# A change to a kernel

A Trainium2 kernel in raw Bass. Each change is traced through the code before it is run; then its result is given, and at the end why.

## The inputs

From the reference program:

~~~python
D_MODEL = 1024
BATCH = 1
SEQ = 128
DEPTH = 2
DEC_BATCH = 1
DEC_SEQ = 128
PAST_LEN = 128
GRID_W = 64
N_EVEN = (DEPTH + 1) // 2
N_ODD = DEPTH // 2
HEAD_DIM = 64
NAT_HEADS = 8
NAT_WIN_H = 8
NAT_WIN_W = 16
DIFF_HEADS = 4
NAT_WIDTH = NAT_HEADS * HEAD_DIM
DIFF_WIDTH = DIFF_HEADS * 2 * HEAD_DIM
EVEN_IN = 3 * NAT_WIDTH + 3 * DIFF_WIDTH
EVEN_OUT = NAT_WIDTH + DIFF_WIDTH
ROPE_THETA = 10000.0
Q_BLOCK = 128
DN_HEADS = 8
DN_DK = 128
DN_DV = 128
DN_QK_WIDTH = DN_HEADS * DN_DK
DN_WIDTH = DN_HEADS * DN_DV
DN_CONV_CH = 2 * DN_QK_WIDTH + DN_WIDTH
DN_CONV = 3
DN_CHUNK = 64
ODD_IN = DN_CONV_CH + 4 * DN_HEADS + DN_WIDTH
N_EXPERTS = 16
N_GROUPS = 4
EXPERTS_PER_GROUP = N_EXPERTS // N_GROUPS
TOP_K = 2
EXPERT_FF = 512
ALPHA = (2 * DEPTH) ** 0.25
BETA = (8 * DEPTH) ** -0.25
EPS = 1e-5
kernel_name = 'nat_diffattn_deltanet_moe_diffusion_step'
F32 = jnp.float32
~~~

The reference program's inputs, by name, type and shape:

~~~text
x_prompt: float32 [1, 128, 1024]
x_sample: float32 [1, 128, 1024]
cache_nat_k: float32 [1, 1, 128, 8, 64]
cache_nat_v: float32 [1, 1, 128, 8, 64]
cache_diff_k: float32 [1, 1, 128, 4, 2, 64]
cache_diff_v: float32 [1, 1, 128, 4, 128]
state_delta: float32 [1, 1, 2, 8, 128, 128]
c: float32 [1, 1024]
c_ctx: float32 [1024]
w_in_even: float32 [1, 1024, 3072]
w_out_even: float32 [1, 1024, 1024]
nat_bias: float32 [1, 8, 15, 31]
diff_lam: float32 [1, 4, 64]
diff_subln: float32 [1, 128]
w_in_odd: float32 [1, 1024, 4128]
conv_odd: float32 [1, 3, 3072]
a_log_odd: float32 [1, 2, 8]
dt_bias_odd: float32 [1, 2, 8]
onorm_odd: float32 [1, 128]
w_out_odd: float32 [1, 1024, 1024]
ada_w: float32 [2, 1024, 6144]
ada_b: float32 [2, 6144]
ln_g: float32 [2, 2, 1024]
ln_b: float32 [2, 2, 1024]
router_w: float32 [1024, 16]
router_b: float32 [16]
moe_wg: float32 [2, 16, 1024, 512]
moe_wu: float32 [2, 16, 1024, 512]
moe_wd: float32 [2, 16, 512, 1024]
~~~

## The kernel

This version passes the check below. Parts that the changes do not touch are left out, as marked.

~~~python
from contextlib import ExitStack
import math
import concourse.bass as bass
from concourse import mybir
P = 128
D = 1024
KC = D // P
T = 256
SLOT = 4096
RING = 6
DEPTH = 2
N_EXP = 16
FF = 512
FC = FF // P
HEADS = 8
EIN0, EOUT0, MOE0, OIN0, OOUT0, MOE1, N_SLOTS = 4, 19, 24, 72, 86, 90, 138
ADA_SLOTS = (list(range(4)) + [EIN0 + 2 * q + 1 for q in range(6)] + [EIN0 + 12 + q for q in range(3)]
# ... lines 18 to 29 stand in the diff
LEVELS = 7
BIG = 1e30
F32 = mybir.dt.float32
ALU = mybir.AluOpType
ACT = mybir.ActivationFunctionType
AX = mybir.AxisListType.X
CONST_W = {}
# ... lines 37 to 43 stand in the diff
EVEN_W = {"rope_c": (0, 64), "rope_s": (64, 128), "window": (128, 256)}
PARAM_W = {}
_at = 0
for _n, _w in (("cond", KC * 32), ("fold", 16), ("ada_b", 192), ("ln_g", 4 * 16), ("ln_b", 4 * 16), ("router", KC * 32),
               ("router_b", 16), ("subln", 1), ("onorm", 1), ("conv", 24 * 3), ("a_log", 16),
# ... lines 49 to 52 left out
def build_program(nc, slots, x_t, consts, even_consts, params, nat_kc, nat_vc, diff_kc, diff_vc, nat_bias, lam_in, state0,
                  y_out, nk_out, nv_out, dk_out, dv_out, st_out):
    ctx = ExitStack()
    with ctx:
        def sb(name, shape):
            return ctx.enter_context(nc.sbuf_tensor(name, shape, F32))
        ring = sb("ring", [P, RING, SLOT])
        res = sb("res", [P, KC, T])
        act_t = sb("act_t", [P, KC, T])
# ... lines 62 to 66 left out
        flags = ctx.enter_context(nc.sbuf_tensor("flags", [P, 3, N_EXP], mybir.dt.int32))
        rstd = sb("rstd", [P, T])[:, :]
        bank = [ctx.enter_context(nc.psum_tensor(f"bank{i}", [P, 512], F32)) for i in range(8)]
        def c_(name):
            a, b = CONST_W[name]
            return cst[:, a:b]
# ... lines 73 to 78 left out
        ident = c_("ident")
        sems = {}
        def S(name):
            if name not in sems:
                sems[name] = ctx.enter_context(nc.semaphore(name))
            return sems[name]
        slot_full = [S(f"slot_full{k}") for k in range(RING)]
        slot_free = [S(f"slot_free{k}") for k in range(RING)]
# ... lines 87 to 121 left out
        def ar(n, reset=False):
            if reset:
                a_at[0] = 0
            a_at[0] += n
            assert a_at[0] <= 17408, a_at[0]
            return arena[:, a_at[0] - n:a_at[0]]
        qkv = ar(6144, True).rearrange("p (s n) -> p s n", s=2)
        heads_t = ar(4096).rearrange("p (w s c n) -> p w s c n", w=4, s=2, c=4)
        nkc = ar(512).rearrange("p (c n) -> p c n", c=4)
        nvc = ar(512)
        dkc = ar(512).rearrange("p (c n) -> p c n", c=4)
        dvc = ar(512)
        bias = ar(1024).rearrange("p (h n) -> p h n", h=8)
        probs = ar(1024).rearrange("p (b j n) -> p b j n", b=2, j=2)
        probs_t = ar(1024).rearrange("p (b j n) -> p b j n", b=2, j=2)
        o_tok = ar(2048).rearrange("p (s n) -> p s n", s=2)
# ... lines 138 to 140 left out
        rope_2 = probs.rearrange("p b j n -> p (b j n)")[:, 512:1024]
        o_sq = qkv[:, 0, 0:1024]
        xg = ar(KC * SLOTS_PAD, True).rearrange("p (c n) -> p c n", c=KC)
        h_tok = ar(2048).rearrange("p (s n) -> p s n", s=2)
        sel = ar(1280).rearrange("p (s n) -> p s n", s=2)
# ... lines 146 to 154 stand in the diff
        pick = ar(256).rearrange("p (s n) -> p s n", s=2)
        s_le, s_perm, s_tmp = (ar(256).rearrange("p (k e) -> p k e", k=16) for _ in range(3))
        s_two = ar(512).rearrange("p (k e) -> p k e", e=16)
        cnt, s_key, s_at, s_off = ar(16), ar(16), ar(16), ar(16)
        s_first, rank_r, gate_r, rank_far = ar(32), ar(32), ar(32), ar(32)
        s_eff, s_lean = ar(16), ar(2)
        logit_t = ar(256)
        y_tok = arena[:, 0:2048].rearrange("p (s n) -> p s n", s=2)
        dqkv = ar(6144, True).rearrange("p (s n) -> p s n", s=2)
        dgate = ar(2048).rearrange("p (s n) -> p s n", s=2)
        qk_t = ar(4096).rearrange("p (w s h n) -> p w s h n", w=2, s=2, h=HEADS)
        work_at = a_at[0]
        zpad = ar(3 * 260).rearrange("p (b s n) -> p b s n", b=3, s=2)
        conv_o = ar(3 * 256).rearrange("p (b s n) -> p b s n", b=3, s=2)
        square = ar(256).rearrange("p (s n) -> p s n", s=2)
        a_at[0] = work_at
        sets = [{}, {}]
        for n in ("X", "XT", "LT", "LM", "Y"):
            for w in sets:
                w[n] = ar(512).rearrange("p (h n) -> p h n", h=4)
# ... lines 175 to 182 left out
        def bcast(ap, n):
            return ap.unsqueeze(2).to_broadcast([ap.shape[0], ap.shape[1], n])
# ... lines 185 to 202 left out
        def at_ring(n0, off=0):
            return (n0 + off) % RING, (n0 + off) // RING
        def wait_slot(eng, n0, off=0, turns=None):
            k, t = at_ring(n0, off)
            if turns is None:
                eng.wait_ge(slot_full[k], 16 * (t + 1))
            else:
                eng.wait_ge(slot_full[k], turns * 16 + 16 * (t + 1))
            return k
        def ada_rows(pe, job, bk, stored=None):
            k, t = at_ring(ADA_SLOTS[job])
            pe.wait_ge(slot_full[k], 16 * (t + 1))
            if job >= 1:
                pe.wait_ge(S("ada_stored"), job if stored is None else stored)
            w = ring[:, k, :].rearrange("p (c n) -> p c n", c=KC)
            for c in range(KC):
                j = c % 4
                last = pe.matmul(bk[32 * j:32 * j + 32, :], p_("cond")[:, 32 * c:32 * c + 32], w[:, c, :],
                                 start=(c < 4), stop=(c >= 4))
            last.then_inc(S("ada_rows"), 1)
        def ada_copy(act, job, bk):
            act.wait_ge(S("ada_rows"), job + 1)
            act.activation(ada_rowbuf[:, job % 2, :], bk[:, :], ACT.Copy).then_inc(S("ada_copied"), 1)
            act.sem_inc(slot_free[at_ring(ADA_SLOTS[job])[0]], 1)
        def ada_columns(pe, job, bk):
            pe.wait_ge(S("ada_copied"), job + 1)
            for m in range(4):
                last = pe.matmul(bk[:, 2 * m:2 * m + 2], ada_rowbuf[:, job % 2, m * P:(m + 1) * P], p_("fold")[:, 0:2],
                                 start=True, stop=True)
            last.then_inc(S("ada_sums"), 1)
        def ada_store(dve, job, bk):
            dve.wait_ge(S("ada_sums"), job + 1)
            sl = slice(8 * job, 8 * job + 8)
            dve.tensor_tensor(mod[:, sl], bk[:, 0:8], p_("ada_b")[:, sl], ALU.add).then_inc(S("ada_stored"), 1)
# ... lines 237 to 246 left out
        def ln_pe(pe, site):
            for half, (name, src) in enumerate((("ln_mean", res), ("ln_var", act_t))):
                for c in range(KC):
# ... lines 250 to 253 left out
                    last = pe.matmul(bank[LN_BANKS[site][half]][:, 0:T], c_("mean"), src[:, c, :], start=(c == 0), stop=(c == KC - 1))
# ... lines 255 to 286 left out
        def ln_dve(dve, ch, site):
            dve.wait_ge(S("ln_mean"), site + 1)
            banks = [bank[b][:, 0:T] for b in LN_BANKS[site]]
            halves = [res[:, 4 * h:4 * h + 4, :] for h in range(2)]
            for h in range(2):
                dve.tensor_tensor(halves[h], halves[h], banks[0].unsqueeze(1).to_broadcast([P, 4, T]),
# ... lines 293 to 297 left out
            for h in (1, 0):
                dve.tensor_tensor(halves[h], halves[h], rstd.unsqueeze(1).to_broadcast([P, 4, T]),
# ... lines 300 to 306 left out
            for k, job in enumerate(LN_JOBS.get(site, ())):
# ... lines 308 to 312 left out
            meet(pool, "pool")
            for c in range(KC):
                i = site * 16 + 2 * c
                pool.tensor_scalar(res[:, c, :], res[:, c, :], ln_scaled[:, 0 + i:i + 1],
                                   ln_scaled[:, 64 + i:65 + i], ALU.mult, ALU.add).then_inc(S("res_scaled"), 1)
# ... lines 318 to 324 stand in the diff
                body(FULL)
            with eng.Else():
                body(LEAN)
                for name in signals:
                    eng.wait_ge(S(name), block_count(layer, len(LEAN) - 1))
                    eng.sem_inc(S(name), len(FULL) - len(LEAN))
                if again:
                    name, done, more = again
                    eng.wait_ge(S(name), done)
                    eng.sem_inc(S(name), more)
        def transposes(pe, bk, srcs):
            for j, src in enumerate(srcs):
                last = pe.transpose(bk[:, j * P:(j + 1) * P], src, ident)
            return last
        def moe_pe(pe, layer, n0):
            L = layer
            for c in range(KC):
                j = c % 4
                last = pe.matmul(bank[1][32 * j:32 * j + 32, 0:T], p_("router")[:, c * 32:c * 32 + 32], act_t[:, c, :],
                                 start=(c < 4), stop=(c >= 4))
            last.then_inc(S("logits_t"), 1)
            for n in range(4):
# ... lines 347 to 349 left out
                if n == 0:
                    pe.wait_ge(S("logits_copied"), L + 1)
                    for s_ in range(2):
                        last = pe.matmul(bank[0][:, s_ * 16:s_ * 16 + 16], logit_t[:, s_ * P:(s_ + 1) * P], p_("fold"),
# ... lines 354 to 356 left out
            pe.matmul(bank[1][:, 0:32], c_("lt"), chosen, start=True, stop=True)
            pe.matmul(bank[1][:, 32:64], c_("mean"), chosen, start=True, stop=True).then_inc(S("rank_done"), 1)
# ... lines 359 to 367 left out
            def rest_of_slots(base):
                pe.wait_ge(S("sel_ready"), 6 * L + 4)
                for c in range(KC):
                    if c >= 4:
                        pe.wait_ge(S("xg_copied"), base + c - 3)
                    for s in range(2):
                        last = pe.matmul(bank[4 + c % 4][:, :], h_tok[:, s, c * P:(c + 1) * P], sel[:, s, P:5 * P],
                                         start=(s == 0), stop=(s == 1))
                    last.then_inc(S("xg_done"), 1)
# ... lines 377 to 426 stand in the diff
                    for t in range(2):
                        d = 4 * t + o
                        last = pe.matmul(bank[4 + d // 2][:, (d % 2) * T:(d % 2) * T + T],
                                         yb[64 * t:64 * t + 64, b, o * P:(o + 1) * P], gb[64 * t:64 * t + 64, b, :],
                                         start=(first and o % 2 == 0), stop=final, skip_group_check=True)
# ... lines 432 to 456 stand in the diff
                    pe.wait_ge(S("xg_copied"), xg_base)
# ... lines 458 to 485 stand in the diff
            either(pe, L, ("gu_done", "hid_done", "y_done", "gt_done"), experts, ("xg_done", 12 * L + 10, 2))
        def moe_act(act, ch, layer, n0):
            L = layer
            act.wait_ge(S("logits_t"), L + 1)
            act.activation(logit_t, bank[1][:, 0:T], ACT.Copy).then_inc(S("logits_copied"), 1)
            act.wait_ge(S("logits"), L + 1)
            act.activation(scores, bank[0][:, 0:32], ACT.Exp, scale=-1.0).then_inc(S("sig_exp"), 1)
            for n in range(4):
                s, q = n // 2, n % 2
                act.wait_ge(S("htok_done"), 4 * L + n + 1)
                act.activation(h_tok[:, s, q * 512:(q + 1) * 512], bank[2 + n][:, :], ACT.Copy).then_inc(S("htok_copied"), 1)
            def first_slots(base):
                for q in range(2):
                    act.wait_ge(S("xg_done"), base + q + 1)
                    act.activation(xg[:, 4 * q:4 * q + 4, 0:P], bank[2 + q][:, :].rearrange("p (c n) -> p c n", c=4), ACT.Copy)\
                       .then_inc(S("xg_copied"), 1)
            def rest_of_slots(base):
# ... lines 503 to 552 stand in the diff
        def moe_dve(dve, ch, layer, n0):
            L = layer
            ch.link(dve.memset(xg[:, :, 2 * T + P:SLOTS_PAD], 0.0))
            dve.wait_ge(S("sig_exp"), L + 1)
            ch.link(dve.tensor_scalar(scores, scores, 1.0, None, ALU.add))
            ch.link(dve.reciprocal(scores, scores))
            sv = scores.rearrange("p (s e) -> p s e", s=2)
            ch.link(dve.tensor_tensor(biased.rearrange("p (s e) -> p s e", s=2), sv,
                                      p_("router_b").unsqueeze(1).to_broadcast([P, 2, 16]), ALU.add))
# ... lines 562 to 573 left out
            def first_best(dst, src, n, rank, top, tmp):
# ... lines 575 to 577 left out
                ch.link(dve.tensor_tensor(tv, sv_, bcast(top, n), ALU.is_equal))
                ch.link(dve.tensor_tensor(tv, tv, rank.unsqueeze(1).to_broadcast([P, 2, n]), ALU.mult))
                ch.link(dve.tensor_reduce(top, tv, AX, ALU.max))
                ch.link(dve.tensor_tensor(dv_, tv, bcast(top, n), ALU.is_equal))
            gsc = g8c[:, 8:16]
            ch.link(dve.tensor_copy(gsc, b8[:, :, 0]))
            first_best(g2, gsc, 4, c_("rank4"), w2[:, 0:2], g8a[:, 0:8])
            in_group = g2.unsqueeze(2).to_broadcast([P, 8, 4])
# ... lines 586 to 590 left out
            first_best(oh1, masked, 16, c_("rank16"), w2[:, 0:2], r_b)
            ch.link(dve.scalar_tensor_tensor(masked, oh1, -3.0 * BIG, masked, ALU.mult, ALU.add))
            first_best(oh2, masked, 16, c_("rank16"), w2[:, 0:2], r_b)
# ... lines 594 to 605 left out
            for s in range(2):
                fixed = s_first[:, 16 * s + FIXED[0]:16 * s + FIXED[1] + 1]
                dve.tensor_tensor(sel[:, s, 0:P].rearrange("p (e n) -> p e n", e=2),
                                  c_("iota")[:, 0:64].unsqueeze(1).to_broadcast([P, 2, 64]), bcast(fixed, 64),
                                  ALU.is_equal).then_inc(S("sel_ready"), 1)
# ... lines 611 to 613 left out
            def over_k(ap):
                return ap.unsqueeze(2).to_broadcast([P, 16, 16])
            def over_e(ap):
                return ap.unsqueeze(1).to_broadcast([P, 16, 16])
            ch.link(dve.scalar_tensor_tensor(s_key, cnt, 16.0, c_("key16"), ALU.mult, ALU.add))
            ch.link(dve.tensor_tensor(s_le, over_e(s_key), over_k(s_key), ALU.is_le))
            ch.link(dve.tensor_reduce(s_at, s_le, AX, ALU.add))
            ch.link(dve.tensor_tensor(s_perm, over_e(s_at), over_k(c_("rank16")), ALU.is_equal))
            ch.link(dve.tensor_tensor(s_tmp, s_perm, over_e(c_("rank16")), ALU.mult))
            ch.link(dve.tensor_reduce(s_at, s_tmp, AX, ALU.add))
            dve.tensor_scalar(flags[:, 0, :], s_at, -3.0, 48.0, ALU.mult, ALU.add).then_inc(S("turns_ready"), 1)
            ch.link(dve.tensor_tensor(s_tmp, s_perm, over_e(cnt), ALU.mult))
            ch.link(dve.tensor_reduce(s_at, s_tmp, AX, ALU.add))
            ch.link(dve.tensor_tensor(s_at, s_at, c_("cap16"), ALU.subtract))
            ch.link(dve.tensor_reduce(s_lean[:, 0:1], s_at, AX, ALU.max))
            ch.link(dve.tensor_scalar(flags[:, 2, 0:1], s_lean[:, 0:1], 0.0, None, ALU.max))
            ch.link(dve.tensor_scalar(s_lean[:, 1:2], s_lean[:, 0:1], 0.0, None, ALU.is_le))
            ch.link(dve.tensor_copy(s_eff, cnt))
            fixed = slice(FIXED[0], FIXED[1] + 1)
            ch.link(dve.tensor_scalar(s_off[:, 0:2], cnt[:, fixed], -1.0, float(LEAN_CAP[0]), ALU.mult, ALU.add))
# ... lines 634 to 639 left out
            dve.tensor_copy(flags[:, 1, :], s_at).then_inc(S("flags_ready"), 1)
            ch.link(dve.tensor_tensor(masked.rearrange("p (s e) -> p s e", s=2), s_first.rearrange("p (s e) -> p s e", s=2),
                                      s_off.unsqueeze(1).to_broadcast([P, 2, 16]), ALU.add))
            for k, oh in enumerate((oh1, oh2)):
                ch.link(dve.tensor_tensor(r_b, oh, masked, ALU.mult))
                ch.link(dve.tensor_reduce(place2[:, 2 * k:2 * k + 2], r_b.rearrange("p (s e) -> p s e", s=2), AX, ALU.add))
            ch.link(dve.tensor_tensor(place_t.rearrange("p (k t) -> p k t", t=5), bcast(place2, 5),
                                      c_("tile5").unsqueeze(1).to_broadcast([P, 4, 5]), ALU.subtract))
            def selection(t0, t1, chain):
                n = (t1 - t0) * P
                for s in range(2):
                    for k, dst in enumerate((sel[:, s, t0 * P:t1 * P], eq[:, s, 0:n])):
                        i5 = (2 * k + s) * 5
                        last = dve.tensor_tensor(dst.rearrange("p (t n) -> p t n", n=P),
                                                 c_("iota").unsqueeze(1).to_broadcast([P, t1 - t0, P]),
                                                 bcast(place_t[:, i5 + t0:i5 + t1], P), ALU.is_equal)
# ... lines 656 to 660 left out
            for src, dst in ((s_first, rank_r), (gates, gate_r)):
# ... lines 662 to 664 left out
                ch.link(dve.tensor_reduce(dst, s_two, AX, ALU.add))
            ch.link(dve.tensor_scalar(rank_far, rank_r, -float(P), None, ALU.add))
            if L == 0:
                dve.wait_ge(S("ada_stored"), ADA_MOE0)
# ... lines 669 to 691 stand in the diff
                    again = Chain(dve, "full_step")
# ... lines 693 to 709 stand in the diff
                    dve.sem_inc(S("full_step"), 2)
            either(dve, L, ("he_ready", "gates_moved", "pick_ready"), experts)
            for b in range(4):
                if b < 2:
                    dve.wait_ge(S("moe_out"), b + 1 + 2 * L)
                dve.wait_ge(S("res_scaled"), 2 * KC * L + 2 * b + 2)
                for o in range(2):
                    for s in range(2):
                        c = 2 * b + o
                        r = res[:, c, s * P:(s + 1) * P]
                        last = dve.scalar_tensor_tensor(r, bank[4 + b][:, o * T + s * P:o * T + (s + 1) * P],
                                                        gate_col(layer, 5, c, s), r, ALU.mult, ALU.add)
                last.then_inc(S("res_ready"), 1)
            dve.wait_ge(S("res_ready"), 8 * L + 8)
        def moe_pool(pool, ch, layer):
# ... lines 725 to 739 stand in the diff
                k = wait_slot(pe, n0, q)
                w = ring[:, k, :].rearrange("p (c n) -> p c n", c=KC)
                for b in range(2):
                    for o in range(2):
                        m = 2 * b + o
                        for c in range(KC):
                            last = pe.matmul(bank[2 * q + b][:, o * T:(o + 1) * T], w[:, c, m * P:(m + 1) * P],
                                             act_t[:, c, :], start=(c == 0), stop=(c == KC - 1))
                    last.then_inc(S("mix_done"), 1)
        def out_dve(dve, ch, layer, n0):
            for q in range(2):
                for b in range(2):
# ... lines 752 to 754 left out
                    for o in range(2):
                        for s in range(2):
                            c = 4 * q + 2 * b + o
                            r = res[:, c, s * P:(s + 1) * P]
                            last = dve.scalar_tensor_tensor(r, bank[2 * q + b][:, o * T + s * P:o * T + (s + 1) * P],
                                                            gate_col(layer, 2, c, s), r, ALU.mult, ALU.add)
                    last.then_inc(S("res_ready"), 1)
                dve.sem_inc(slot_free[at_ring(n0, q)[0]], 1)
# ... lines 763 to 768 left out
        def mask4(ap):
            return ap.unsqueeze(1).to_broadcast([P, 4, P])
        def level_mask(name, lv):
            at = lv - 1 if name == "half" else lv
            return mask4(c_(name)[:, at * P:(at + 1) * P])
# ... lines 774 to 776 left out
        def delta_pe(pe):
            def tr(i):
# ... lines 779 to 781 left out
                for s in range(2):
                    last = pe.transpose(bank[4 + i % 2][:, s * P:(s + 1) * P], conv_o[:, i % 3, s, :], ident)
                last.then_inc(S("tok_done"), 1)
            for i in range(24):
# ... lines 786 to 788 left out
                w = ring[:, k, :].rearrange("p (c n) -> p c n", c=KC)
                for c in range(KC):
                    last = pe.matmul(bank[i % 3][:, 0:T], w[:, c, (i % 4) * P:(i % 4 + 1) * P], act_t[:, c, :],
# ... lines 792 to 806 left out
            for q in range(2):
                k = wait_slot(pe, OIN0, 12 + q)
                w = ring[:, k, :].rearrange("p (c n) -> p c n", c=KC)
                for s in range(2):
# ... lines 811 to 819 left out
                    if q == 0 and s == 1:
                        pe.wait_ge(S("g_ready"), 1)
                        gv = g_tok.rearrange("p (s d h) -> p s d h", s=2, d=2)
                        for i, (m, d) in enumerate((("le", 0), ("ge", 1), ("gt", 0), ("lt", 1))):
                            last = pe.matmul(bank[7][:, i * 16:i * 16 + 16], c_(m), gv[:, :, d, :], start=True, stop=True)
                        last.then_inc(S("gsum_done"), 1)
                    for n in ((), range(0, 3), range(3, 6), range(6, 8))[2 * q + s]:
                        w_, s_, hq = n // 4, (n // 2) % 2, n % 2
# ... lines 828 to 832 left out
                        col = w_ * 1024 + 4 * hq * P
                        transposes(pe, bank[4 + n % 2], [dqkv[:, s_, col + j * P:col + (j + 1) * P] for j in range(4)])\
# ... lines 835 to 841 left out
            for s in range(2):
                for u in range(2):
# ... lines 844 to 848 left out
                    for d, name in enumerate(("LM", "Y")):
                        pe.wait_ge(S(("gm_forward", "gm_backward")[d]), i + 1)
                        pe.matmul(bank[4 * u + d][:, :], c_(DIRS[d][1]), w[name].rearrange("p h n -> p (h n)"),
# ... lines 852 to 935 left out
        def delta_act(act, ch):
            ab = ab_raw.rearrange("p (s n) -> p s n", s=2)
            for i in range(24):
# ... lines 939 to 943 left out
                act.activation(zpad[:, i % 3, :, 1:129], bank[i % 3][:, 0:T].rearrange("p (s n) -> p s n", s=2),
                               ACT.Copy).then_inc(S("z_copied"), 1)
                if i % 4 == 3:
                    act.sem_inc(slot_free[at_ring(OIN0, 2 * (i // 4))[0]], 1)
                if i % 4 == 0 and i >= 4:
                    ada_copy(act, ADA_MOE0 + i // 4 - 1, bank[6])
                if i >= 1:
                    act.wait_ge(S("conv_sum"), i)
                    act.activation(conv_o[:, (i - 1) % 3], conv_o[:, (i - 1) % 3], ACT.Silu).then_inc(S("conv_done"), 1)
# ... lines 953 to 966 left out
            act.activation(conv_o[:, 23 % 3], conv_o[:, 23 % 3], ACT.Silu).then_inc(S("conv_done"), 1)
# ... lines 968 to 979 left out
            for q in range(2):
                for s in range(2):
# ... lines 982 to 984 left out
                    if s == 1:
                        act.sem_inc(slot_free[at_ring(OIN0, 12 + q)[0]], 1)
# ... lines 987 to 1000 left out
            for s in range(2):
# ... lines 1002 to 1005 left out
                for u in range(2):
                    act.wait_ge(S("x0_done"), 2 * s + u + 1)
                    act.activation(sets[u]["X"], heads4(bank[4 * u][:, :]), ACT.Copy).then_inc(S("x0_copied"), 1)
                for lv in range(1, LEVELS):
                    for u in range(2):
                        act.wait_ge(S("ly_done"), lev(s, lv, u))
                        act.activation(sets[u]["Y"], heads4(bank[4 * u][:, :]), ACT.Copy).then_inc(S("ly_copied"), 1)
# ... lines 1013 to 1028 left out
            act.sem_inc(S("dot_banks_free"), 1)
        def delta_pool(pool, ch):
# ... lines 1031 to 1037 left out
            for s in range(2):
# ... lines 1039 to 1042 left out
                for u in range(2):
                    w = sets[u]
                    pool.wait_ge(S("lt_masked"), 2 * s + u + 1)
                    pool.tensor_tensor(w["XT"], w["XT"], mask4(ident), ALU.add).then_inc(S("xt0_ready"), 1)
# ... lines 1047 to 1083 left out
        def delta_dve(dve, ch):
# ... lines 1085 to 1090 left out
            def qk_norm(n):
                w, s, hq = n // 4, (n // 2) % 2, n % 2
                at = w * 1024 + 4 * hq * P
# ... lines 1094 to 1132 left out
            dve.tensor_tensor(g_tok.rearrange("p (s n) -> p s n", s=2), sp_a.rearrange("p (s n) -> p s n", s=2),
                              negA.unsqueeze(1).to_broadcast([P, 2, 16]), ALU.mult).then_inc(S("g_ready"), 1)
# ... lines 1135 to 1238 left out
        def _(pe):
# ... lines 1240 to 1263 left out
            for n in range(8):
                wi, s = n // 2, n % 2
                col = (0, 512, 1536, 2048)[wi]
# ... lines 1267 to 1275 left out
            def sc(p):
# ... lines 1277 to 1279 left out
                for j in range(2):
                    bk = bank[p % 2 + 6 * j]
# ... lines 1282 to 1361 left out
        def _(act):
            ch = Chain(act, "act_step")
            act.wait_ge(S("params_in"), 16)
            act.activation(p_("cond"), p_("cond"), ACT.Silu).then_inc(S("cond_ready"), 1)
            ada_copy(act, 0, bank[6])
            act.wait_ge(S("x_in"), 16)
            act.activation(res[:, :, :], act_t[:, :, :], ACT.Copy, scale=ALPHA).then_inc(S("alpha_x"), 1)
# ... lines 1369 to 1380 left out
            for n in range(12):
# ... lines 1382 to 1392 left out
                act.sem_inc(S("proj_copied"), 1)
                if s == 1:
                    act.sem_inc(slot_free[at_ring(EIN0, 2 * q)[0]], 1)
                if s == 0 and q in (1, 2, 4, 5):
                    act.sem_inc(S("kv_out_ready"), 1)
# ... lines 1398 to 1436 left out
            for g in range(2):
                act.wait_ge(S("ot_done"), g + 1)
                act.activation(act_t[:, 0:4, g * P:(g + 1) * P], bank[g][:, :].rearrange("p (c n) -> p c n", c=4), ACT.Copy)\
                   .then_inc(S("ot_copied"), 1)
            for g in range(2):
                act.wait_ge(S("ot_done"), g + 3)
                act.activation(act_t[:, 4:8, g * P:(g + 1) * P], bank[2 + g][:, :].rearrange("p (c n) -> p c n", c=4),
                               ACT.Copy, scale=sub_g).then_inc(S("ot_copied"), 1)
# ... lines 1445 to 1455 left out
            for g in range(4):
                s, q = g // 2, g % 2
                act.wait_ge(S("yt_done"), g + 1)
                act.activation(y_tok[:, s, q * 512:(q + 1) * 512], bank[g + 2][:, :], ACT.Copy).then_inc(S("y_ready"), 1)
        @block.vector
        def _(dve):
            ch = Chain(dve, "dve_step")
            dve.wait_ge(S("params_in"), 16)
            for i, name in enumerate(("ln_g", "ln_b")):
# ... lines 1465 to 1473 left out
            dve.sem_inc(S("first_mod"), 1)
# ... lines 1475 to 1482 left out
            for q in range(6):
# ... lines 1484 to 1493 left out
                ch.link(dve.tensor_tensor(t1, bank[n % 4][:, :].rearrange("p (h n) -> p h n", h=8),
                                          ec_("rope_c").unsqueeze(1).to_broadcast([P, 8, 64]), ALU.mult))
                for b in range(2):
                    for a in range(2):
                        ch.link(dve.tensor_tensor(t2[:, :, a, b, :], src[:, :, a, 1 - b, :],
                                                  sn[:, a, b, :].unsqueeze(1).to_broadcast([P, 8, 16]), ALU.mult))
# ... lines 1500 to 1504 left out
                dve.sem_inc(S("proj_copied"), 1)
                dve.sem_inc(slot_free[at_ring(EIN0, 2 * q)[0]], 1)
# ... lines 1507 to 1549 left out
            dve.sem_inc(S("o_normed"), 1)
# ... lines 1551 to 1565 left out
        def _(sp):
            sp.dma_start(par[:, :], params).then_inc(S("params_in"), 16)
            sp.dma_start(ident, consts[:, 0:P]).then_inc(S("ident_in"), 16)
            for k in range(RING):
                sp.dma_start(ring[:, k, :], slots[k]).then_inc(slot_full[k], 16)
                if k == ADA_FIRST - 1:
                    sp.dma_start(cst[:, P:N_CONST], consts[:, P:N_CONST]).then_inc(S("consts_in"), 16)
            for pos in range(RING, N_SLOTS):
                k = pos % RING
                layer = 0 if MOE0 <= pos < MOE0 + 3 * N_EXP else 1 if pos >= MOE1 else None
# ... lines 1576 to 1588 stand in the diff
        @block.gpsimd
        def _(pool):
            ch = Chain(pool, "pool_step")
            pool.dma_start(act_t[:, :, :], x_t).then_inc(S("x_in"), 16)
# ... lines 1593 to 1599 left out
            pool.tensor_tensor(bias, bias, ec_("window").unsqueeze(1).to_broadcast([P, 8, P]), ALU.add).then_inc(S("bias_ready"), 1)
# ... lines 1601 to 1615 left out
def shape_constants():
# ... lines 1617 to 1620 left out
    out = {"ident": r == c, "mean": np.full((P, P), 1.0 / D), "le": r <= c, "gt": r > c, "ge": r >= c, "lt": r < c}
# ... lines 1622 to 1625 left out
    ar = (i // 64).astype(f)[:, None] * inv
    ac = (i % 64).astype(f)[:, None] * inv
    out["rope_c"] = np.concatenate([np.cos(ar), np.cos(ar), np.cos(ac), np.cos(ac)], 1)
    out["rope_s"] = np.concatenate([-np.sin(ar), np.sin(ar), -np.sin(ac), np.sin(ac)], 1)
    start = np.clip(i % 64 - 8, 0, 48)[:, None]
    ok = ((c % 64) >= start) & ((c % 64) < start + 16)
    out["window"] = np.where(ok, 0.0, -BIG)
    out["iota"] = np.broadcast_to(1.0 + np.arange(P), (P, P))
    out["tile5"] = np.broadcast_to(128.0 * np.arange(5), (P, 5))
# ... lines 1635 to 1641 stand in the diff
    import numpy as np
    import concourse.bacc as bacc
    from concourse.bass_utils import run_bass_kernel_spmd as run
    a = {k: np.asarray(v) for k, v in inputs.items()}
# ... lines 1646 to 1651 left out
    def moe_slots(l):
        out = []
        for e in range(N_EXP):
# ... lines 1655 to 1661 left out
    for at, block in ((MOE0, moe_slots(0)), (MOE1, moe_slots(1)), (EOUT0, rows(a["w_out_even"][0], 512)),
                      (OOUT0, rows(a["w_out_odd"][0], 512))):
        order.update({at + i: w for i, w in enumerate(block)})
    for at, block in ((EIN0, rows(a["w_in_even"][0], 512)),
                      (OIN0, rows(np.concatenate([w_odd[:, :3072], w_odd[:, 3104:]], 1), 512))):
        order.update({at + i + min(i, 6): w for i, w in enumerate(block)})
# ... lines 1668 to 1670 left out
    x_t = np.ascontiguousarray(x.reshape(2, P, KC, P).transpose(3, 2, 0, 1).reshape(P, KC, T))
# ... lines 1672 to 1713 left out
~~~

## The check

Each version is built for the chip and then run in the instruction-level simulator with its race detector on. The run must end, and the outputs must be finite and agree with the reference within bounds. A version can fail by a data race, a semaphore race, a deadlock, NaN or inf, wrong values, a read of memory that it has not written, or a refusal by the build. The simulator fills memory that was never written with NaN and refuses most reads of bytes that still belong to an earlier tile. The race detector takes semaphore waits and drains, with what follows from them, as order. Queue order serves between TensorE's matmuls and transposes, except in the row-tile case below; on another engine it does not order a compute instruction's write after an earlier compute instruction's read, whatever the distance. It also counts as data races, when nothing orders them, two engines on one PSUM bank and 32-partition quadrant, reads included; two matmuls from different row tiles of one tiling mode into one bank and quadrant; and two Pool instructions in which different Q7 cores both read or both write the same 16 partitions, the cores being counted from each operand's start partition. A wait on an engine's compute instruction covers its earlier compute instructions. Most reads of SBUF or PSUM bytes last written under another tensor's name are refused, padding included.

## Change 1, to the kernel above

~~~diff
--- before.py
+++ after.py
@@ -18,12 +18,14 @@
              + [EOUT0 + 2 + q for q in range(3)] + [OIN0 + 2 * q + 1 for q in range(6)] + [OOUT0 + 2, OOUT0 + 3])
 ADA_FIRST, ADA_PROJ, ADA_EVEN, ADA_MOE0, ADA_ODD, N_ADA = 4, 10, 13, 16, 22, 24
 FIXED = (14, 15)
-TURNS = (0, 1, 7, 2, 8, 5, 9, 3, 10, 6, 11, 4, 12, 13, 14, 15)
-LEAN_CAP = (64, 64) + (128,) * 3 + (64,) * 2 + (32,) * 9
+UNITS = ((0,), (1,), (8, 9), (2,), (5,), (10, 11), (3,), (6,), (12, 13), (4,), (7,), (14, 15))
+SEQ = [(r, m) for unit in UNITS for m in range(3) for r in unit]
+LEAN_CAP = (64, 64) + (128,) * 3 + (64,) * 3 + (32,) * 8
 def full_cap(r):
     return T if r < 2 else min(T, 2 * T // (r - 1))
-LEAN = [(i, r, w * j, w) for i, r in enumerate(TURNS) for w in (min(LEAN_CAP[r], 64),) for j in range(LEAN_CAP[r] // w)]
-FULL = [(i, r, 64 * j, 64) for i, r in enumerate(TURNS) for j in range(-(-full_cap(r) // 64))]
+LEAN = [b for unit in UNITS for b in ([tuple((r, 0) for r in unit)] if len(unit) == 2 else
+                                      [((unit[0], 64 * j),) for j in range(LEAN_CAP[unit[0]] // 64)])]
+FULL = [((r, 64 * j),) for unit in UNITS for r in unit for j in range(-(-full_cap(r) // 64))]
 SLOTS_PAD = 3 * T
 ALPHA = (2 * DEPTH) ** 0.25
 EPS = 1e-5
@@ -37,7 +39,7 @@
 _at = 0
 for _n, _w in (("ident", 128), ("mean", 128), ("le", 128), ("gt", 128), ("ge", 128), ("lt", 128),
                ("level", LEVELS * 128), ("half", (LEVELS - 1) * 128), ("iota", 128), ("tile5", 5), ("rank4", 4), ("rank16", 16),
-               ("key16", 16), ("cap16", 16), ("fold32", 64)):
+               ("key16", 16), ("cap16", 16)):
     CONST_W[_n] = (_at, _at + _w)
     _at += _w
 N_CONST = _at
@@ -146,9 +148,7 @@
         eq = ar(1024).rearrange("p (s n) -> p s n", s=2)
         xe = ar(1024).rearrange("p (b c n) -> p b c n", b=2, c=KC)
         sg = ar(256)
-        sh = ar(128)
-        hb = ar(512).rearrange("p (b n) -> p b n", b=2)
-        raw = ar(1024).rearrange("p (b n) -> p b n", b=2)
+        hb = ar(256)
         ht = ar(256)
         yb = ar(1024).rearrange("p (b n) -> p b n", b=2)
         gb = ar(512).rearrange("p (b n) -> p b n", b=2)
@@ -318,7 +318,9 @@
         def block_count(layer, n):
             return len(FULL) * layer + n + 1
         def last_of_rank(plan, n):
-            return n + 1 == len(plan) or plan[n + 1][1] != plan[n][1]
+            return n + 1 == len(plan) or plan[n + 1][0][0] != plan[n][-1][0]
+        def slot_of(n0, r, m):
+            return at_ring(n0, SEQ.index((r, m)))[0]
         def either(eng, layer, signals, body, again=None):
             over = eng.value_load(flags[0:1, 2, 0:1], min_val=0, max_val=T)
             with eng.If(over > 0):
@@ -377,50 +379,36 @@
                 pe.wait_ge(S("xg_copied"), base + 8)
             pe.wait_ge(S("sel_ready"), 6 * L + 2)
             first_slots()
-            def gate_up(i, x, bk, wide, final):
+            def gate_up(parts, x, bk, final):
+                wide = 64 // len(parts)
                 for m in range(2):
-                    k = wait_slot(pe, n0, 3 * i + m)
-                    w = ring[:, k, :].rearrange("p (c n) -> p c n", c=4)
-                    if wide == 64:
-                        for c in range(4):
+                    ws = []
+                    for r, at in parts:
+                        k = wait_slot(pe, n0, SEQ.index((r, m)))
+                        ws.append(ring[:, k, :].rearrange("p (c n) -> p c n", c=4))
+                    for c in range(4):
+                        for e, w in enumerate(ws):
                             for t in range(2):
-                                last = pe.matmul(bk[64 * t:64 * t + 64, :], x[:, 4 * m + c, 0:64], w[:, c, 512 * t:512 * t + 512],
+                                to = 64 * t + wide * e
+                                last = pe.matmul(bk[to:to + wide, :], x[:, 4 * m + c, wide * e:wide * e + wide],
+                                                 w[:, c, 512 * t:512 * t + 512],
                                                  start=(m == 0 and c == 0), stop=(m == 1 and c == 3))
-                    else:
-                        for q in range(2):
-                            for t in range(2):
-                                for h in range(2):
-                                    c = 2 * q + h
-                                    at = 64 * t + 32 * h
-                                    last = pe.matmul(bk[at:at + 32, :], x[:, 4 * m + c, 0:32], w[:, c, 512 * t:512 * t + 512],
-                                                     start=(m == 0 and q == 0), stop=(m == 1 and q == 1))
-                    if m == 0 and final:
-                        last.then_inc(slot_free[k], 1)
+                            if m == 0 and c == 3 and final:
+                                last.then_inc(slot_free[slot_of(n0, parts[e][0], 0)], 1)
                 return last
-            def hidden(n, wide):
-                if wide == 64:
-                    return transposes(pe, bank[2], [hb[:, n % 2, j * P:(j + 1) * P] for j in range(2)])
-                for j in range(4):
-                    last = pe.matmul(bank[2][:, 64 * j:64 * j + 64], raw[:, n % 2, j * P:(j + 1) * P], c_("fold32"),
-                                     start=True, stop=True)
-                return last
-            def down(i, wide):
-                k = wait_slot(pe, n0, 3 * i + 2)
-                w = ring[:, k, :].rearrange("p (f n) -> p f n", f=FC)
-                if wide == 64:
-                    for f in range(FC):
-                        col = (f % 2) * P + (f // 2) * 64
+            def down(parts):
+                wide = 64 // len(parts)
+                ws = []
+                for r, at in parts:
+                    k = wait_slot(pe, n0, SEQ.index((r, 2)))
+                    ws.append(ring[:, k, :].rearrange("p (f n) -> p f n", f=FC))
+                for f in range(FC):
+                    col = (f % 2) * P + (f // 2) * 64
+                    for e, w in enumerate(ws):
                         for t in range(2):
-                            last = pe.matmul(bank[3][64 * t:64 * t + 64, :], ht[:, col:col + 64], w[:, f, 512 * t:512 * t + 512],
-                                             start=(f == 0), stop=(f == FC - 1))
-                    return last
-                for q in range(2):
-                    for t in range(2):
-                        for h in range(2):
-                            at = 64 * t + 32 * h
-                            col = q * 64 + h * 32
-                            last = pe.matmul(bank[3][at:at + 32, :], ht[:, col:col + 32], w[:, 2 * h + q, 512 * t:512 * t + 512],
-                                             start=(q == 0), stop=(q == 1))
+                            to = 64 * t + wide * e
+                            last = pe.matmul(bank[3][to:to + wide, :], ht[:, col + wide * e:col + wide * e + wide],
+                                             w[:, f, 512 * t:512 * t + 512], start=(f == 0), stop=(f == FC - 1))
                 return last
             def combine(b, first, final):
                 for o in range(4):
@@ -432,25 +420,27 @@
                     if final and o % 2 == 1:
                         last.then_inc(S("moe_out"), 1)
             def products(plan, n):
-                i, r, at, wide = plan[n]
                 x = xg[:, :, 64 * n:64 * n + 64] if n == 0 or (n == 1 and plan is LEAN) else xe[:, n % 2]
-                gate_up(i, x, bank[n % 2], wide, n > 0 and last_of_rank(plan, n)).then_inc(S("gu_done"), 1)
-            def turned(plan, n):
-                wide = plan[n][3]
+                gate_up(plan[n], x, bank[n % 2], n > 0 and last_of_rank(plan, n)).then_inc(S("gu_done"), 1)
+            def outputs(plan, n):
                 nb = block_count(L, n)
-                pe.wait_ge(S("he_ready" if wide == 64 else "gu_read"), nb)
+                pe.wait_ge(S("he_ready"), nb)
+                transposes(pe, bank[2], [hb[:, j * P:(j + 1) * P] for j in range(2)]).then_inc(S("hid_done"), 1)
+                pe.wait_ge(S("pick_ready"), nb)
                 if n >= 1:
                     pe.wait_ge(S("gates_moved"), nb - 1)
-                hidden(n, wide).then_inc(S("hid_done"), 1)
-            def outputs(plan, n):
-                i, r, at, wide = plan[n]
-                nb = block_count(L, n)
-                pe.wait_ge(S("hid_copied" if wide == 64 else "he_ready"), nb)
+                for s_ in range(2):
+                    last = pe.transpose(bank[2][:, T + s_ * P:T + (s_ + 1) * P], pick[:, s_, :], ident)
+                last.then_inc(S("gt_done"), 1)
+                pe.wait_ge(S("hid_copied"), nb)
                 if n >= 1:
                     pe.wait_ge(S("y_copied"), nb - 1)
-                down(i, wide).then_inc(S("y_done"), 1)
-                pe.wait_ge(S("pick_ready"), nb)
-                transposes(pe, bank[2], [pick[:, s_, :] for s_ in range(2)]).then_inc(S("gt_done"), 1)
+                down(plan[n]).then_inc(S("y_done"), 1)
+            def combined(plan, n):
+                nb = block_count(L, n)
+                pe.wait_ge(S("y_copied"), nb)
+                pe.wait_ge(S("gates_moved"), nb)
+                combine(n % 2, n == 0, n + 1 == len(plan))
             def experts(plan):
                 xg_base = 12 * L + 2
                 if plan is FULL:
@@ -458,28 +448,19 @@
                     pe.wait_ge(S("sel_ready"), 6 * L + 6)
                     first_slots()
                     rest_of_slots(xg_base + 2)
+                outputs(plan, 0)
                 pe.wait_ge(S("xe_ready"), block_count(L, 1))
                 products(plan, 1)
-                for n in range(2):
-                    turned(plan, n)
-                    outputs(plan, n)
+                outputs(plan, 1)
                 if plan is LEAN:
                     rest_of_slots(xg_base)
-                for n in range(2, len(plan) + 2):
-                    if n < len(plan):
-                        nb = block_count(L, n)
-                        pe.wait_ge(S("xe_ready"), nb)
-                        pe.wait_ge(S("gu_read"), nb - 2)
-                        pe.wait_ge(S("he_ready"), nb - 2)
-                        products(plan, n)
-                    if 3 <= n <= len(plan):
-                        turned(plan, n - 1)
-                    nb = block_count(L, n - 2)
-                    pe.wait_ge(S("y_copied"), nb)
-                    pe.wait_ge(S("gates_moved"), nb)
-                    combine(n % 2, n == 2, n == len(plan) + 1)
-                    if 3 <= n <= len(plan):
-                        outputs(plan, n - 1)
+                combined(plan, 0)
+                for n in range(2, len(plan)):
+                    pe.wait_ge(S("xe_ready"), block_count(L, n))
+                    products(plan, n)
+                    combined(plan, n - 1)
+                    outputs(plan, n)
+                combined(plan, len(plan) - 1)
             pe.wait_ge(S("xg_copied"), 12 * L + 2)
             products(LEAN, 0)
             pe.wait_ge(S("flags_ready"), L + 1)
@@ -503,50 +484,32 @@
                 for c in range(KC):
                     act.wait_ge(S("xg_done"), base + c + 1)
                     act.activation(xg[:, c, P:5 * P], bank[4 + c % 4][:, :], ACT.Copy).then_inc(S("xg_copied"), 1)
-            def first_read(plan, n):
-                i, r, at, wide = plan[n]
+            def reads(plan, n):
                 nb = block_count(L, n)
                 act.wait_ge(S("gu_done"), nb)
-                if wide == 64:
-                    before = [m for m in range(n) if plan[m][3] == 64]
-                    if before:
-                        act.wait_ge(S("he_ready"), block_count(L, before[-1]))
-                    act.activation(sg, bank[n % 2][:, 0:256], ACT.Silu).then_inc(S("gu_read"), 1)
-                else:
-                    act.wait_ge(S("hid_done"), nb - 2)
-                    act.activation(raw[:, n % 2, :], bank[n % 2][:, :], ACT.Copy).then_inc(S("gu_read"), 1)
+                if n >= 1:
+                    act.wait_ge(S("he_ready"), nb - 1)
+                act.activation(sg, bank[n % 2][:, 0:256], ACT.Silu).then_inc(S("gu_read"), 1)
                 if last_of_rank(plan, n):
                     for m in range(0 if n == 0 else 1, 2):
-                        act.sem_inc(slot_free[at_ring(n0, 3 * i + m)[0]], 1)
-            def second_read(plan, n):
-                i, r, at, wide = plan[n]
-                nb = block_count(L, n)
+                        for r, at in plan[n]:
+                            act.sem_inc(slot_free[slot_of(n0, r, m)], 1)
                 act.wait_ge(S("hid_done"), nb)
-                if wide == 64:
-                    act.activation(ht, bank[2][:, 0:256], ACT.Copy).then_inc(S("hid_copied"), 1)
-                else:
-                    act.wait_ge(S("he_ready"), nb - 1)
-                    act.activation(sh, bank[2][:, 0:P], ACT.Silu).then_inc(S("hid_copied"), 1)
+                act.activation(ht, bank[2][:, 0:256], ACT.Copy).then_inc(S("hid_copied"), 1)
                 act.wait_ge(S("y_done"), nb)
+                if last_of_rank(plan, n):
+                    for r, at in plan[n]:
+                        act.sem_inc(slot_free[slot_of(n0, r, 2)], 1)
                 act.activation(yb[:, n % 2, :], bank[3][:, :], ACT.Copy).then_inc(S("y_copied"), 1)
-                if last_of_rank(plan, n):
-                    act.sem_inc(slot_free[at_ring(n0, 3 * i + 2)[0]], 1)
             def experts(plan):
                 xg_base = 12 * L + 2
-                first_read(plan, 0)
                 if plan is FULL:
                     first_slots(xg_base)
                     rest_of_slots(xg_base + 2)
-                first_read(plan, 1)
-                for n in range(2):
-                    second_read(plan, n)
-                if plan is LEAN:
-                    rest_of_slots(xg_base)
-                for n in range(2, len(plan) + 1):
-                    if n < len(plan):
-                        first_read(plan, n)
-                    if n >= 3:
-                        second_read(plan, n - 1)
+                for n in range(len(plan)):
+                    reads(plan, n)
+                    if n == 1 and plan is LEAN:
+                        rest_of_slots(xg_base)
             first_slots(12 * L)
             act.wait_ge(S("flags_ready"), L + 1)
             either(act, L, ("gu_read", "hid_copied", "y_copied"), experts, ("xg_copied", 12 * L + 10, 2))
@@ -669,23 +632,20 @@
                 fold_norm(dve, ch, 1, 1, 0)
             def product(plan, n):
                 nb = block_count(L, n)
-                if plan[n][3] == 32:
-                    dve.wait_ge(S("hid_copied"), nb)
-                    dve.tensor_tensor(ht[:, 0:P], sh, bank[2][:, P:2 * P], ALU.mult).then_inc(S("he_ready"), 1)
-                else:
-                    dve.wait_ge(S("gu_read"), nb)
-                    dve.tensor_tensor(hb[:, n % 2, :], sg, bank[n % 2][:, 256:512], ALU.mult).then_inc(S("he_ready"), 1)
+                dve.wait_ge(S("gu_read"), nb)
+                dve.tensor_tensor(hb, sg, bank[n % 2][:, 256:512], ALU.mult).then_inc(S("he_ready"), 1)
             def gates_to_slots(plan, n):
                 dve.wait_ge(S("gt_done"), block_count(L, n))
-                dve.tensor_copy(gb[:, n % 2, :], bank[2][:, 0:256]).then_inc(S("gates_moved"), 1)
+                dve.tensor_copy(gb[:, n % 2, :], bank[2][:, 256:512]).then_inc(S("gates_moved"), 1)
             def picks(plan, n):
-                i, r, at, wide = plan[n]
+                wide = 64 // len(plan[n])
                 for s in range(2):
-                    col = 16 * s + r
-                    last = dve.tensor_scalar(pick[:, s, :].rearrange("p (b n) -> p b n", n=wide),
-                                             c_("iota")[:, at % P:at % P + wide].unsqueeze(1).to_broadcast([P, P // wide, wide]),
-                                             (rank_far if at >= P else rank_r)[:, col:col + 1], gate_r[:, col:col + 1],
-                                             ALU.is_equal, ALU.mult)
+                    for e, (r, at) in enumerate(plan[n]):
+                        col = 16 * s + r
+                        last = dve.tensor_scalar(pick[:, s, :].rearrange("p (b n) -> p b n", n=64)[:, :, wide * e:wide * e + wide],
+                                                 c_("iota")[:, at % P:at % P + wide].unsqueeze(1).to_broadcast([P, 2, wide]),
+                                                 (rank_far if at >= P else rank_r)[:, col:col + 1], gate_r[:, col:col + 1],
+                                                 ALU.is_equal, ALU.mult)
                 last.then_inc(S("pick_ready"), 1)
             def experts(plan):
                 if plan is FULL:
@@ -693,17 +653,12 @@
                     again.n = 2 * L
                     dve.wait_ge(S("xg_done"), 12 * L + 2)
                     selection(0, 1, again)
-                product(plan, 0)
                 picks(plan, 0)
-                product(plan, 1)
-                for n in range(1, len(plan) + 1):
-                    if n >= 3 and plan[n - 1][3] == 32:
-                        product(plan, n - 1)
-                    if 2 <= n < len(plan) and plan[n][3] == 64:
-                        product(plan, n)
-                    gates_to_slots(plan, n - 1)
-                    if n < len(plan):
-                        picks(plan, n)
+                for n in range(len(plan)):
+                    product(plan, n)
+                    gates_to_slots(plan, n)
+                    if n + 1 < len(plan):
+                        picks(plan, n + 1)
                 if plan is LEAN:
                     dve.wait_ge(S("sel_ready"), 6 * L + 4)
                     dve.sem_inc(S("sel_ready"), 2)
@@ -725,15 +680,19 @@
             L = layer
             pool.wait_ge(S("flags_ready"), L + 1)
             def experts(plan):
-                for n, (i, r, j, wide) in enumerate(plan):
+                for n, parts in enumerate(plan):
                     if n == 0 or (n == 1 and plan is LEAN):
                         pool.sem_inc(S("xe_ready"), 1)
                         continue
-                    at = pool.value_load(flags[0:1, 1, r:r + 1], min_val=0, max_val=2 * T + (2 * 64 if plan is LEAN else 0))
-                    pool.wait_ge(S("xg_copied"), 12 * L + (10 if plan is LEAN else 12))
-                    if n >= 2:
-                        pool.wait_ge(S("gu_done"), block_count(L, n - 2))
-                    pool.tensor_copy(xe[:, n % 2, :, 0:wide], xg[:, :, bass.ds(at + j, wide)]).then_inc(S("xe_ready"), 1)
+                    wide = 64 // len(parts)
+                    if n == 2 or (n == 1 and plan is FULL):
+                        pool.wait_ge(S("xg_copied"), 12 * L + (10 if plan is LEAN else 12))
+                    for e, (r, j) in enumerate(parts):
+                        at = pool.value_load(flags[0:1, 1, r:r + 1], min_val=0, max_val=2 * T + (2 * 64 if plan is LEAN else 0))
+                        if n >= 2 and e == 0:
+                            pool.wait_ge(S("gu_done"), block_count(L, n - 2))
+                        last = pool.tensor_copy(xe[:, n % 2, :, wide * e:wide * e + wide], xg[:, :, bass.ds(at + j, wide)])
+                    last.then_inc(S("xe_ready"), 1)
             either(pool, L, ("xe_ready",), experts)
         def out_pe(pe, layer, n0):
             for q in range(2):
@@ -1576,13 +1535,13 @@
                 row = pos
                 if layer is not None:
                     n0 = (MOE0, MOE1)[layer]
-                    i, m = (pos - n0) // 3, (pos - n0) % 3
-                    if i == len(FIXED) and m == 0:
+                    r, m = SEQ[pos - n0]
+                    if pos == n0 + 3 * len(FIXED):
                         sp.wait_ge(S("turns_ready"), layer + 1)
-                    if i < len(FIXED):
-                        at = 3 * FIXED[i]
-                    elif m == 0:
-                        at = sp.value_load(flags[0:1, 0, TURNS[i]:TURNS[i] + 1], min_val=0, max_val=3 * N_EXP - 3)
+                    if r < len(FIXED):
+                        at = 3 * FIXED[r]
+                    else:
+                        at = sp.value_load(flags[0:1, 0, r:r + 1], min_val=0, max_val=3 * N_EXP - 3)
                     row = at + (n0 + m)
                 sp.wait_ge(slot_free[k], pos // RING)
                 sp.dma_start(ring[:, k, :], slots[bass.ds(row, 1)].rearrange("a p n -> (a p) n")).then_inc(slot_full[k], 16)
@@ -1635,7 +1594,6 @@
     out["rank4"] = np.broadcast_to(4.0 - np.arange(4), (P, 4))
     out["key16"] = np.broadcast_to(16.0 - np.arange(16) + sum(1e4 * (2 - k) * (np.arange(16) == e) for k, e in enumerate(FIXED)), (P, 16))
     out["cap16"] = np.broadcast_to(np.asarray(LEAN_CAP, f), (P, 16))
-    out["fold32"] = (r // 64 == c[:, :64] // 32) & (r % 32 == c[:, :64] % 32)
     out["rank16"] = np.broadcast_to(16.0 - np.arange(16), (P, 16))
     return [np.ascontiguousarray(np.concatenate([np.asarray(out[n], f) for n in names], 1)) for names in (CONST_W, EVEN_W)]
 def kernel(**inputs):
~~~

### Trace

1. The hunks in order.
- Constants: `TURNS` gives way to `UNITS` and `SEQ`. `LEAN_CAP` gives rank 7 a cap of 64. `LEAN` and `FULL` become lists of blocks, each a tuple of (rank, offset) parts.
- `fold32` leaves `consts`.
- Arena: `sh` and `raw` go, and `hb` becomes one 256-column buffer.
- `last_of_rank` is reworded and `slot_of` added.
- PE: `gate_up` and `down` take parts. `outputs` puts hidden and gate transposes into bank 2, columns 0:256 and 256:512. `combined` and a new `experts` order follow.
- ACT: one `reads` per block (`sg`, `ht`, `yb`, `slot_free`).
- DVE: `product`, `gates_to_slots` (now from `bank[2][:, 256:512]`), `picks`, and the loop.
- Pool: two copies per pair, with one `xe_ready`.
- SP: `SEQ` decides the row.
- Host: the `fold32` line goes.

2. Plan sizes. `SEQ` has 10... corrected: 8 single units of 3 positions and 4 pairs of 6, which is 48 = 3 * 16, matching `MOE0 + 3 * N_EXP`. LEAN has 5 single-block units (ranks 0, 1, 5, 6, 7), 3 two-block units (2, 3, 4) and 4 pairs: 5 + 6 + 4 = 15 blocks. FULL has 34. `LEAN_CAP` has 2 + 3 + 3 + 8 = 16 entries, so it fills `cap16`.

3. Could SP load the wrong expert, or too early? `SEQ[0:6]` holds ranks 0 and 1 with m = 0, 1, 2, read from `FIXED`. Position 6 is (8,0), where SP waits for `turns_ready`. Each later row is three times the expert plus n0 + m, as the host orders slots. SP's flag loads now recur at every m, up to position 47, but that load precedes its DMA, whose `slot_full` PE needs before layer 0 can end. Layer 1's flag write comes after that, so it is ordered.

4. Does a pair starve the ring? (8,9) fills positions 6 to 11, all six slots. Positions 0 to 5 are released as follows. ACT frees m = 0 and 1 of rank 0 and m = 1 of rank 1; PE frees m = 0 of rank 1 through `n > 0 and last_of_rank`; ACT frees both m = 2. In `gate_up` the increment stands after the `t` loop, once per `e`. Products(3), rank 2, needs positions 12 to 14, which reuse the slots of 6, 7 and 8: (8,0), (9,0) and (8,1). These are released by PE at c == 3 and by `reads(2)`. No cycle appears. In FULL, rank 9's slots are already resident while rank 8 runs. The last pair releases the same way.

5. Pair matmuls: with `wide` 32 the outputs start at partitions 0, 64, 32 and 96, each its own quadrant, K = 128. The Trainium skill's PSUM page says `first_mm` clears only the bank in the quadrants written, so the four interleaved groups stay independent. All use the full row range, so no two row tiles meet.

6. Pool and picks. The pair copies write xe columns 0:32 and 32:64 from partition 0, and the increment is on the second, covering the first. Reuse of `xe[n % 2]` waits for `gu_done` of n - 2. `picks` writes columns 32e to 32e + 32 of both 64-wide repeats, so all 128 columns are written. The largest window, 640 + 64 + 64 = 768, ends at `SLOTS_PAD`.

7. Single buffers. Could `hb` be overwritten while PE transposes it? DVE reaches `product(n + 1)` only after `gates_to_slots(n)` waited for `gt_done`, and those transposes come later on PE than the ones that read `hb`. Closed. `sg` is held by `he_ready` at nb - 1, `ht` by ACT's earlier wait on `y_done`, and `yb` and `gb` by the combine that precedes the next outputs.

8. Bank 2 is now shared by two results. Is each read of it kept apart from the other write? Take block 0 of layer 0, nb = 1. PE runs:
`pe.wait_ge(S("he_ready"), nb)`, then the hidden transposes into `bank[2]` columns 0:256 with `hid_done`; then `pe.wait_ge(S("pick_ready"), nb)`; then two `pe.transpose(bank[2][:, T + s_ * P:...])` with `gt_done`; only then `pe.wait_ge(S("hid_copied"), nb)`.
ACT runs `act.wait_ge(S("hid_done"), nb)` and `act.activation(ht, bank[2][:, 0:256], ACT.Copy)`, with `hid_copied`.
So ACT's read starts on `hid_done`, while PE's gate transposes are held only by `pick_ready`.

9. Does `pick_ready` imply the copy? DVE calls `picks(plan, 0)` before `product(plan, 0)`, so `pick_ready` 1 is up before `he_ready` 1. For n >= 1, `picks(n)` also precedes `product(n)`, and the added `gates_moved` at nb - 1 concerns the previous block. None depends on this block's `hid_copied`. The gate transposes (128 partitions, bank 2) and ACT's copy (same bank, all quadrants) are therefore unordered. Disjoint columns do not separate them: the PSUM page counts a bank by quadrant, TensorE write against ScalarE read included.

10. A second pair follows: `gates_to_slots` waits for `gt_done` only and reads `bank[2][:, 256:512]`, while ACT may still be reading 0:256. Read against read on one bank and quadrant is counted too. In the removed code the two results took turns: `gt_done` transposes came after `hid_copied` or `he_ready`, and the next `hidden` waited for `gates_moved`. That wait on the copy is what the new order lost.

11. Other banks: bank 3 is rewritten only after `y_copied` nb - 1. Bank n % 2 is rewritten only after `he_ready` of n - 2, which follows ACT's `sg` read and ends DVE's read. Both close.

12. Weighing: slots, rows, pair layout and buffer reuse close. Bank 2 does not. PE's gate transposes are queued straight behind the hidden ones in every block of both plans, while ACT's copy is released at the same moment; no chain orders them. It should be met in the first expert block of layer 0, ahead of any output value. The forecast is a data race in the form of a PSUM bank conflict.

Verdict before the run: it fails with a data race (chance of passing: 3 in 100).

### Result

The version failed with a data race.

~~~text
PsumBankConflict: PSUM bank conflict (core 0): Activation READ(bank2) and the earlier PE WRITE(bank2) both use PSUM bank 2, partitions 0-31, and nothing orders them: the earlier instruction is PE instruction #608 and engine Activation is only synchronized with PE instructions through #606.
Prior Instruction I-2463 :  PE Matmult out=[dt.float32@bank2_set+384:[[512, 128], [1, 128]]] in=[dt.float32@cst_set:[[2617, 128], [1, 128]], dt.float32@arena_set+13952:[[17408, 128], [1, 128]]] start_tensor_calc=True stop_tensor_calc=True is_transpose=True tile_size=(128, 128) tile_position=(0, 0)  update:S[gt_done]++1
Current Instruction I-7743 : ACT Activation wait:S[hid_done]>=1 out=[dt.float32@arena_set+12032:[[17408, 128], [1, 256]]] in=[dt.float32@bank2_set:[[512, 128], [1, 256]], 0, 1, 0] func=ActivationFunctionType.Copy  update:S[hid_copied]++1
~~~

## Trying a fix

Steps 8 and 9 found this: PE instruction #608 is the second gate transpose (bank2+384, `gt_done`). ACT's copy into `ht` waits only for `hid_done` >= 1, PE's #606. PE waits for `hid_copied` too late; taking that wait before the gate transposes also separates step 10's reads.

~~~diff
--- before.py
+++ after.py
@@ -427,4 +427,5 @@
                 pe.wait_ge(S("he_ready"), nb)
                 transposes(pe, bank[2], [hb[:, j * P:(j + 1) * P] for j in range(2)]).then_inc(S("hid_done"), 1)
+                pe.wait_ge(S("hid_copied"), nb)
                 pe.wait_ge(S("pick_ready"), nb)
                 if n >= 1:
@@ -433,5 +434,4 @@
                     last = pe.transpose(bank[2][:, T + s_ * P:T + (s_ + 1) * P], pick[:, s_, :], ident)
                 last.then_inc(S("gt_done"), 1)
-                pe.wait_ge(S("hid_copied"), nb)
                 if n >= 1:
                     pe.wait_ge(S("y_copied"), nb - 1)
~~~

ACT's bank 2 read now ends before the gate transposes, and so before DVE's read behind `gt_done`. The next hidden transposes wait for `he_ready`, whose product follows `gates_to_slots`. No cycle arises, since `hid_copied` needs only `hid_done` and earlier work, and no count changes. The risk left is a hidden fault: the shifted arena against left-out code, or the FULL path. A pass is likely. Chance of passing: 84 in 100.

The patched version passed the check.

The run confirms that waiting for `hid_copied` before the gate transposes closes both bank 2 conflicts, and no arena or FULL fault showed; which plans the run took is not shown, and the patched version was not run on a chip. The patch cures the fault. It gives up the overlap of ACT's copy with the gate transposes and with DVE's gate copy, which shared bank 2 could not allow. The side-by-side columns stay.

## Why change 1 failed

The Trainium skill's PSUM page counts accesses by bank and 32-partition quadrant, so disjoint columns do not keep two engines apart. Before the change, the waits on `hid_copied` or `he_ready` and on `gates_moved` made the two results take turns in bank 2.

A chip would be harmed too if the accesses overlap: that page measured PSUM_COLLISION for TensorE writes against ScalarE reads, with wrong read data. This kernel on a chip: not run.

The trace in hindsight. The forecast was right. Steps 8 and 9 decided it.

Step 4 is false in "Products(3), rank 2, needs positions 12 to 14". `gate_up` loops `for m in range(2)`, so it needs positions 12 and 13; 14 is read by `down`. Its "ACT frees m = 0 and 1 of rank 0" holds for LEAN only: in FULL, block 0 does not end rank 0, and PE frees m = 0 at the rank's last block. The conclusion there does not change.

Step 10's second pair, DVE's read of columns 256:512 against ACT's read of 0:256, is not named by the message. The patched version orders it too, since `gt_done` now comes after `hid_copied`. The passing run also agrees with the closings on slots, rows and single buffers.

To carry over. When a change puts a second result into free columns of a PSUM bank, check that each engine's accesses to one result are ordered with every other engine's accesses to the other result wherever they share a 32-partition quadrant, two reads included. By the Trainium skill's PSUM page, disjoint columns there do not keep engines apart.
